# A change to a kernel

A Trainium2 kernel in raw Bass. Each change is traced through the code before it is run; then its result is given, and at the end why.

## The inputs

From the reference program:

~~~python
D_MODEL = 1024
BATCH = 1
SEQ = 512
DEPTH = 1
DEC_BATCH = 8
DEC_SEQ = 4
PAST_LEN = 4096
PAGE_SIZE = 128
MIX_WIDTH = D_MODEL
GROUP_W = MIX_WIDTH // 4
D_FF = 2816
NORM_EPS = 1e-6
A_CONV = 3
A_COLS = 3 * GROUP_W
B_CONV = 31
B_LN_EPS = 1e-5
B_COLS = 2 * GROUP_W
C_HEAD = 64
C_HEADS = GROUP_W // C_HEAD
C_DECAY_LORA = 32
C_A_LORA = 32
C_V_LORA = 16
C_G_LORA = 64
C_GN_EPS = 64e-5
C_COLS = 3 * GROUP_W + C_DECAY_LORA + C_A_LORA + C_G_LORA
POOL_WINDOWS = (2, 4, 8, 16)
POOL_GROUPS = len(POOL_WINDOWS)
POOL_GW = GROUP_W // POOL_GROUPS
POOL_BUF = max(POOL_WINDOWS) - 1
D_COLS = GROUP_W
IN_COLS = A_COLS + B_COLS + C_COLS + D_COLS
kernel_name = 'hymba_style_conv_rwkv7_pool_macaron_decoder_step'
~~~

The reference program's inputs, by name, type and shape:

~~~text
x_prompt: float32 [1, 512, 1024]
x_sample: float32 [8, 4, 1024]
state_conv_a: float32 [1, 8, 2, 256]
state_conv_b: float32 [1, 8, 30, 256]
state_shift_c: float32 [1, 8, 896]
state_wkv_c: float32 [1, 8, 4, 64, 64]
state_pool_d: float32 [1, 8, 15, 256]
ffn1_pre_g: float32 [1, 1024]
ffn1_post_g: float32 [1, 1024]
ffn1_w_gate: float32 [1, 1024, 2816]
ffn1_w_up: float32 [1, 1024, 2816]
ffn1_w_down: float32 [1, 2816, 1024]
mix_pre_g: float32 [1, 1024]
mix_post_g: float32 [1, 1024]
w_in: float32 [1, 1024, 2432]
w_out: float32 [1, 1024, 1024]
a_conv_w: float32 [1, 3, 256]
b_conv_w: float32 [1, 31, 256]
b_conv_b: float32 [1, 256]
b_ln_g: float32 [1, 256]
b_ln_b: float32 [1, 256]
c_mu: float32 [1, 896]
c_w0: float32 [1, 256]
c_w2: float32 [1, 32, 256]
c_a0: float32 [1, 256]
c_a2: float32 [1, 32, 256]
c_g2: float32 [1, 64, 256]
c_v0: float32 [0, 256]
c_v1: float32 [0, 256, 16]
c_v2: float32 [0, 16, 256]
c_k_k: float32 [1, 256]
c_k_a: float32 [1, 256]
c_r_k: float32 [1, 4, 64]
c_ln_g: float32 [1, 256]
c_ln_b: float32 [1, 256]
d_w: float32 [1, 4, 64, 64]
d_scale: float32 [1, 256]
ffn2_pre_g: float32 [1, 1024]
ffn2_post_g: float32 [1, 1024]
ffn2_w_gate: float32 [1, 1024, 2816]
ffn2_w_up: float32 [1, 1024, 2816]
ffn2_w_down: float32 [1, 2816, 1024]
~~~

## The kernel

This version passes the check below. Parts that the changes do not touch are left out, as marked.

~~~python
import numpy as np
from contextlib import ExitStack
import concourse.bass as bass
from concourse import mybir
F32 = mybir.dt.float32
F32R = mybir.dt.float32r
ALU = mybir.AluOpType
ACT = mybir.ActivationFunctionType
MUL, ADD, SUB = ALU.mult, ALU.add, ALU.subtract
P = 128
D = 1024
KD = D // P
# ... lines 13 to 21 left out
C = 64
# ... lines 23 to 41 left out
for _name, _k in (("ident", P), ("ones", P), ("hb", P), ("mask", C + P), ("lev", 6 * C), ("scan", N), ("cnt", 32),
# ... lines 43 to 53 left out
def constants():
    c = np.zeros((P, NCON), np.float32)
    s, t = np.arange(P)[:, None], np.arange(P)[None, :]
    c[:, CCOL["ident"]:][:, :P] = s == t
# ... lines 58 to 61 left out
    for n, b in enumerate(LEVELS):
        r, q = s % C, t[:, :C]
        near = (r // (2 * b) == q // (2 * b)) & (r // b != q // b)
        c[:, CCOL["lev"] + n * C:][:, :C] = near & (r < q if n == 0 else r > q) | (r == q)
# ... lines 66 to 81 left out
def program(nc, a, o):
    with ExitStack() as ctx:
        sems = {}
        def S(name):
            if name not in sems:
                sems[name] = ctx.enter_context(nc.semaphore(name))
            return sems[name]
# ... lines 89 to 155 left out
        nib = at("wkv", "nib", [2, 2, C])
# ... lines 157 to 161 left out
        tt_ = at("wkv", "tt", [2, 2, 2, C])
        tf = at("wkv", "tf", [2, 2, C])
        xx = at("wkv", "xx", [2, 2, C])
# ... lines 165 to 191 left out
        ps = ctx.enter_context(nc.psum_tensor("ps", [P, 8, 512], F32))
        def pair(n):
            return ps[:, 2 * n:2 * n + 2, 0:H]
        def C_(name, n=P, k=0, rows=P):
            return con[0:rows, CCOL[name] + k:CCOL[name] + k + n]
        def par_(name, k):
            return par[:, PCOL[name] + k:PCOL[name] + k + 1]
        ident, ones, hb = C_("ident"), C_("ones"), C_("hb")
# ... lines 200 to 211 left out
        def split_hi(act, u0, i, s, k, skip=0):
# ... lines 213 to 215 left out
            act.activation(wh[:, s % 4, 0:k, :], raw[:, s % RAW, 0:k, :], ACT.Copy
# ... lines 217 to 225 left out
        def product(pe, out, s, order, right_h, right_l, before=None, opens=True, closes=True, parts=(0, 1)):
# ... lines 227 to 245 left out
        def spread_root_pe(pe):
            pe.wait_ge(S("n_rec"), 1)
            for t in range(6):
                k, j = divmod(t, 3)
                wide = P if j < 2 else H - 2 * P
                last = pe.matmul(ps[:, 6 + k, P * j:P * j + wide], st[:, 2, t:t + 1].to_broadcast([P, P]),
                                 ident[:, P - wide:P], start=True, stop=True)
            last.then_inc(S("n_spread"), 1)
        def root_act(act):
            act.wait_ge(S("n_first"), 1)
            act.activation(st[:, 1, 0:6], st2[:, 0, 0:6], ACT.Sqrt, scale=1.0 / D, bias=C_("eps", 1)).then_inc(S("n_root"), 1)
        def rb_act(act):
            act.wait_ge(S("n_spread"), 1)
            act.activation(halves(rb[:]), pair(3), ACT.Copy).then_inc(S("n_rb"), 1)
# ... lines 260 to 278 left out
        def half_spread_pe(pe, n, h, second):
            pe.wait_ge(S("n_rec"), mark(n, h, second) + 1)
            src = st2[:, 3] if second else st[:, 2]
            for j in range(3):
                wide = P if j < 2 else H - 2 * P
                last = pe.matmul(ps[:, 4 + 2 * second + h, P * j:P * j + wide],
                                 src[:, 3 * h + j:3 * h + j + 1].to_broadcast([P, P]), ident[:, P - wide:P], start=True, stop=True)
            last.then_inc(S("n_spread"), 1)
        def half_root_act(act, n, h, second):
            if second:
                act.wait_ge(S("h_square"), 10 * (n // 2) + 5 * h + 5)
                act.activation(st2[:, 2, trio(h)], st2[:, 0, trio(h)], ACT.Sqrt, scale=1.0 / D, bias=C_("eps", 1)).then_inc(S("n_root"), 1)
            elif n == 3:
                act.wait_ge(S("n_sum"), mark(n, h) + 1)
                act.activation(st[:, 1, trio(h)], ps[:, h, 0:3], ACT.Sqrt, scale=1.0 / D, bias=C_("eps", 1)).then_inc(S("n_root"), 1)
# ... lines 294 to 296 left out
        def half_rb_act(act, n, h, second):
            act.wait_ge(S("n_spread"), mark(n, h, second) + 1)
            act.activation((rb if second else rbp)[:, part_of(h)], ps[:, 4 + 2 * second + h, 0:H], ACT.Copy,
# ... lines 300 to 385 left out
        def first_act(act):
            for k in range(KD):
                act.wait_ge(S(f"in_x{k}"), 16)
                act.activation(xh[:, k], x[:, k], ACT.Copy, scale=par_("g0", k)).then_inc(S("n_xh"), 1)
# ... lines 390 to 402 left out
        def high_act(act, n, h, k):
            c = part_of(h)
            act.wait_ge(S("h_x_new"), row(n, h, k) + 1 - KD)
            act.activation(xh[:, k, c], x[:, k, c], ACT.Copy, scale=par_(f"g{n + 1}", k)).then_inc(S("n_xh"), 1)
# ... lines 407 to 756 left out
        def steps(t, at_, pad):
            return t[..., at_:at_ + NB * (pad + NT)].rearrange("p (b c) -> p b c", c=pad + NT)[:, :, pad:]
        def comp(t):
            return t.rearrange("p (b c) -> p b c", c=NT)
        def pieces(dst, m, at_, pad):
            src = pair(in_pair(m))
            return ((dst[:, pad:pad + H], src[:, 0], rb[:, 0:H]), (dst[:, pad + H:pad + NP_], src[:, 1, 0:HP], rb[:, H:NP_]),
                    (steps(dst, at_, pad), comp(src[:, 1, HP:H]), comp(rb[:, NP_:N])))
# ... lines 765 to 806 left out
            z1 = zb[:, p, k:k + NP_]
            z2 = zb[:, p, 542:].rearrange("p (b c) -> p b c", c=34)[:, :, k:k + NT]
            y1, y2 = yb[:, p, 0:NP_], comp(yb[:, p, DT])
            if k == 0:
                eng.tensor_scalar(y1, z1, w, par_("bb", p), MUL, ADD)
                return eng.tensor_scalar(y2, z2, w, par_("bb", p), MUL, ADD)
            eng.scalar_tensor_tensor(y1, z1, w, y1, MUL, ADD)
            return eng.scalar_tensor_tensor(y2, z2, w, y2, MUL, ADD)
        def mixer_pool(pool):
            pool.wait_ge(S("in_sta"), 16)
            pool.wait_ge(S("n_rb"), 5)
            pool.wait_ge(S("h_x_new"), 2 * KD)
            z = lambda name, k, c: stap[:, SCOL[name]:SCOL[name] + 2 * NB * c].rearrange("p (i b c) -> p i b c", i=2, c=c)[:, k]
            pool.memset(pc[:, :, 0:1], 0.0)
            pool.tensor_copy(pc[:, :, 513:].rearrange("p i (b c) -> p i b c", c=5)[:, :, :, 0],
                             stap[:, 0:7 * NB].rearrange("p (i b) -> p i b", b=NB)).then_inc(S("pads"), 1)
            pool.memset(ub[:, :, 0:2], 0.0)
            pool.memset(zb[:, :, 0:30], 0.0)
            for i in range(2):
                pool.tensor_copy(ub[:, i, 514:].rearrange("p (b c) -> p b c", c=6)[:, :, 0:2], z("u", i, 2))
                last = pool.tensor_copy(zb[:, i, 542:].rearrange("p (b c) -> p b c", c=34)[:, :, 0:30], z("z", i, 30))
            last.then_inc(S("pads"), 1)
            in_out(pool, V1)
            s3 = so[:, 0:7 * (1 + NB)].rearrange("p (i c) -> p i c", i=7)
            pool.tensor_copy(s3[:, :, 0:1], pc[:, :, 512:513])
            pool.tensor_copy(s3[:, :, 1:], pc[:, :, 513:].rearrange("p i (b c) -> p i b c", c=5)[:, :, :, 4]).then_inc(S("so"), 1)
            pool.wait_ge(S("xm"), 7)
            pool.wait_ge(S("so"), 1)
            pool.memset(db[:, :, 0:15], 0.0)
            for i in range(2):
                last = pool.tensor_copy(db[:, i, 527:].rearrange("p (b c) -> p b c", c=19)[:, :, 0:15], z("d", i, 15))
            last.then_inc(S("pads"), 1)
            in_out(pool, DD1)
            pool.wait_ge(S("lora"), 6)
            pool.wait_ge(S("pads"), 3)
            pool.tensor_tensor(d1[:, :, 1:], db[:, :, 1:], db[:, :, :-1], ADD).then_inc(S("pool_d"), 1)
            pool.wait_ge(S("pool_d"), 1)
            pool.tensor_tensor(d2[:, :, 3:], d1[:, :, 3:], d1[:, :, 1:-2], ADD).then_inc(S("pool_d"), 1)
            pool.wait_ge(S("pool_d"), 2)
            pool.tensor_tensor(d1[:, 1, 7:], d2[:, 1, 7:], d2[:, 1, 3:-4], ADD).then_inc(S("pool_d"), 1)
            pool.wait_ge(S("pool_d"), 3)
            pool.tensor_tensor(d2[64:P, 1, 15:], d1[64:P, 1, 15:], d1[64:P, 1, 7:-8], ADD).then_inc(S("pool_d"), 1)
            do = Chain(pool, "pool_steps")
            pool.wait_ge(S("pool_d"), 4)
            pool.wait_ge(S("fac"), 2)
            pool.wait_ge(S("out_d"), OUT_D * 16)
            pool.wait_ge(S("out_a"), OUT_A * 16)
            in_out(pool, NIN - 1)
            do(pool.memset(sst[:], 0.0))
            pool.sem_inc(S("c_zero"), 1)
            for t in range(4):
                wkv_pool(pool, t, do)
        NSTAGE = 13
        HOPS = {0: "in0", 1: "u0", 2: "s0", 3: "in1", 4: "u1", 5: "s1", 6: "y"}
        BESIDE = {(0, 2): "q0", (0, 3): "q1", (0, 5): "q2", (0, 6): "q3", (0, 8): "q4", (0, 10): "q5", (0, 12): "q6",
                  (1, 1): "q7", (1, 3): "q8", (1, 5): "q9", (1, 7): "w2", (1, 9): "x0", (1, 11): "x1",
                  (2, 1): "w3", (2, 3): "y0", (2, 5): "y1", (2, 7): "y2", (2, 9): "y3",
                  (3, 11): "b_mean", (3, 12): "b_var"}
        RING = []
        for t in range(4):
            for s in range(NSTAGE):
                RING.append(("r", t, s))
                step = BESIDE.get((t, s), "none")
                if step[0] in "qx":
                    RING.append((step[0], int(step[1:])))
                if step in ("b_mean", "b_var"):
                    RING.append(("b", 0 if step == "b_mean" else 1))
        RING += [("spare",), ("b", 2)]
        def place(name):
            return RING.index(name)
        def bank(name, p):
            return ps[:, 2 * (place(name) % 2) + p]
        def left(pe, name, p):
            if name[0] == "r":
                pe.wait_ge(S(f"r{name[2]}"), 2 * name[1] + p + 1)
            elif name[0] == "q":
                pe.wait_ge(S(f"q{name[1]}"), p + 1)
            elif name[0] == "x":
                pe.wait_ge(S("q10"), name[1] + 1)
            else:
                pe.wait_ge(S(("b_cen", "b_dev", "b_norm")[name[1]]), (2, 1, 2)[name[1]])
        def freed(pe, name, p):
            n = place(name) - 2
            while n >= 0 and (RING[n][0] == "spare" or RING[n][0] == "x" and RING[n][1] != p):
                n -= 2
            if n >= 0:
                left(pe, RING[n], p)
        def freed_all(pe, k):
            for name in RING[-4:]:
                if place(name) % 2 == k and name[0] != "spare":
                    for p in range(2):
                        left(pe, name, p)
        def wait_job(eng, t, s, p):
            eng.wait_ge(S("job"), (t * NSTAGE + s) * 2 + p + 1)
        hp = [slice(0, 64), slice(64, P)]
        HC = "p (h c) -> p h c"
        def span(t, c):
            return slice(P * t + C * c, P * t + C * c + C)
        def keys(of, rows, p, t, c):
            return of[p][rows, 2 * P * t + P * c:2 * P * t + P * c + P]
        def rows(c):
            return hp[1 - c]
        def cols(c):
            return slice(C * (1 - c), C * (1 - c) + C)
        def wkv_pe(pe, t, s):
            tok_ = slice(P * t, P * t + P)
            def job(p):
                freed(pe, ("r", t, s), p)
                return bank(("r", t, s), p)
            for p in range(2):
                if s == 0:
                    b = job(p)
                    for c in range(2):
                        pe.transpose(b[:, P * c:P * c + P], keys(hk, slice(0, P), p, t, c), ident)
                    last = pe.transpose(b[:, 2 * P:3 * P], v[:, p, tok_], ident)
# ... lines 922 to 948 stand in the diff
                b = [job(h) for h in range(2)]
                for p in range(2):
                    for c in range(2):
                        at_ = (2 * p + 1 - c) * P
                        for h in range(2):
                            last = pe.matmul(b[h][:, at_:at_ + P].rearrange("p (a n) -> p a n", a=2), keys(sk, hp[h], p, t, c),
                                             ar[hp[h], p, :, span(t, c)], start=True, stop=True)
                last.then_inc(S("job"), 2)
            if s == 4:
                if t >= 2:
                    pe.wait_ge(S("c_u"), 2 * (t - 2) + 2)
                for p in range(2):
                    pe.wait_ge(S("ak"), 2 * t + 2)
                    pe.wait_ge(S("r0"), 2 * t + p + 1)
                    for h in range(2):
                        k = P * p + C * h
                        for c in range(2):
                            last = pe.matmul(ps[rows(c), 4 + t % 2, k:k + C], akb[hp[c], p, h], bv[hp[c], t % 2, p, 2, C * h:C * h + C],
                                             start=k == 0, stop=t == 0, skip_group_check=True)
                if t == 0:
                    last.then_inc(S("c_injob"), 1)
        def chain_pe(pe, t, hop):
            if hop == "none":
                return
            k = t % 2
            if hop in ("in0", "in1"):
                c = int(hop[2])
                ch = 2 * t + c
                if ch:
                    pe.wait_ge(S("c_s"), ch)
                    for p in range(2):
                        last = pe.matmul(ps[rows(c), 4 + k, P * p:P * p + P], ar[:, p, 0, span(t, c)], sst[:, (ch - 1) % 2, p],
                                         start=False, stop=True, skip_group_check=True)
                    last.then_inc(S("c_injob"), 1)
                    pe.wait_ge(S("dg"), 2 * t + c)
                    for p in range(2):
                        pe.matmul(ps[:, 6, P * p:P * p + P], dg[:, p, c], sst[:, (ch - 1) % 2, p], start=p == 0, stop=False,
                                  skip_group_check=True)
                if c == 1:
                    out_pe(pe, t, 0)
            elif hop in ("u0", "u1"):
                c = int(hop[1])
                pe.wait_ge(S("c_in"), 2 * t + c + 1)
                for p in range(2):
                    pe.wait_ge(S("r12"), 2 * t + p + 1)
                    for h in range(2):
                        q = P * p + C * h
                        last = pe.matmul(ps[rows(c), 4 + k, 256 + q:256 + q + C], tf[rows(c), p, h],
                                         rhs[rows(c), p, C * h:C * h + C], start=True, stop=True)
                last.then_inc(S("c_ujob"), 1)
            elif hop in ("s0", "s1"):
                c = int(hop[1])
                ch = 2 * t + c
                pe.wait_ge(S("uv"), t + 1)
                pe.wait_ge(S("c_u"), ch + 1)
                for p in range(2):
                    last = pe.matmul(ps[:, 6, P * p:P * p + P], bv[:, k, p, c], uv[:, k, p, c], start=ch == 0 and p == 0, stop=True,
                                     skip_group_check=True)
                last.then_inc(S("c_sjob"), 1)
            else:
                out_pe(pe, t, 1)
        def out_pe(pe, t, c):
            ch, k = 2 * t + c, t % 2
            if c == 0 and t:
                pe.wait_ge(S("y_out"), t)
            if c == 0:
                pe.wait_ge(S("r1"), 2 * t + 2)
            for p in range(2):
                own = slice(P * p + C * c, P * p + C * c + C)
                if ch:
                    pe.matmul(ps[:, 7, own], sst[:, (ch - 1) % 2, p], ar[:, p, 1, span(t, c)], start=p + c == 0, stop=False,
                              skip_group_check=True)
                for h in range(2):
                    last = pe.matmul(ps[hp[h], 7, own], uv[:, k, p, c, C * h:C * h + C], rbk[:, k, p, h, cols(c)],
                                     start=ch == 0 and p == 0, stop=True, skip_group_check=True)
            if c == 1:
                last.then_inc(S("c_yjob"), 1)
        def wkv_act(act, t, s):
            def done(p):
                wait_job(act, t, s, p)
                return bank(("r", t, s), p)
# ... lines 1030 to 1041 stand in the diff
            two = "p (a b) -> p a b"
            if hop in ("in0", "in1"):
                c = int(hop[2])
                act.wait_ge(S("c_injob"), 2 * t + c + 1)
                act.activation(rhs[rows(c)], ps[rows(c), 4 + k, 0:256].rearrange(two, a=2), ACT.Copy).then_inc(S("c_in"), 1)
            if hop in ("u0", "u1"):
                c = int(hop[1])
                act.wait_ge(S("c_ujob"), 2 * t + c + 1)
                act.activation(uv[rows(c), k, :, c], ps[rows(c), 4 + k, 256:512].rearrange(two, a=2), ACT.Copy).then_inc(S("c_u"), 1)
            if hop in ("s0", "s1"):
                ch = 2 * t + int(hop[1])
                act.wait_ge(S("c_sjob"), ch + 1)
                act.wait_ge(S("c_zero"), 1)
                for h in range(2):
                    dst = sst[hp[h], ch % 2, :, C * h:C * h + C] if ch < NC_ - 1 else sfin[hp[h]]
                    last = act.activation(dst, ps[hp[h], 6, 0:256].rearrange(two, a=2)[:, :, C * h:C * h + C], ACT.Copy)
                last.then_inc(S("c_s"), 1)
            if hop == "y":
                act.wait_ge(S("c_yjob"), t + 1)
                act.activation(yc[:, :, P * t:P * t + P], ps[:, 7, 0:256].rearrange(two, a=2), ACT.Copy).then_inc(S("y_out"), 1)
        def wkv_pool(pool, t, do):
            for s in range(NSTAGE):
                if s == 0:
                    pool.wait_ge(S("r0"), 2 * t + 2)
                    do(pool.tensor_copy(uv[0:64, t % 2, :, 0], bv[0:64, t % 2, :, 2]))
                    do(pool.tensor_copy(uv[64:P, t % 2, :, 1], bv[64:P, t % 2, :, 2]))
                    pool.sem_inc(S("uv"), 1)
                q_pool(pool, BESIDE.get((t, s), "none"), do)
            for c in range(2):
                if t or c:
                    if t:
                        pool.wait_ge(S("c_s"), 2 * t)
                    for p in range(2):
                        do(pool.tensor_scalar(dg[:, p, c], ident, pend[:, p, 2 * t + c:2 * t + c + 1], None, MUL))
                    pool.sem_inc(S("dg"), 1)
        def wkv_dve(dve, t, s, fill):
            def done(p):
                wait_job(dve, t, s, p)
                return bank(("r", t, s), p)
            if s == 1:
                quads = "p (i c w k) -> p i c w k"
                ick = "p i (c k) -> p i c k"
                def part(h):
                    return done(h).rearrange(quads, i=2, c=2, w=2)
                def own(c, kind):
                    two = ps[hp[c if kind == "b" else 1 - c], 2 * (place(("r", t, 1)) % 2):2 * (place(("r", t, 1)) % 2) + 2]
                    return two.rearrange("p h (i c w k) -> p h i c w k", i=2, c=2, w=2)[:, :, :, c, 0]
                hik = "p i h k -> p h i k"
                strict = C_("mask", C).unsqueeze(1).unsqueeze(1)
                upto = C_("mask", P, C).rearrange(HC, h=2).unsqueeze(1).to_broadcast([P, 2, 2, C])
                wait_job(dve, t, s, 1)
                for c in range(2):
                    dve.tensor_tensor(nib[hp[c]].rearrange(hik), own(c, "b"), strict[hp[c]].to_broadcast([64, 2, 2, C]), MUL).then_inc(S("near"), 1)
                four = "p i h k -> p (i h) k"
                dve.wait_ge(S("near"), 2 * t + 2)
                dve.tensor_tensor(nib[:].rearrange(four), nib[:].rearrange(four), C_("idc", C).unsqueeze(1).to_broadcast([P, 4, C]), ADD
                                  ).then_inc(S("unit"), 1)
                dve.wait_ge(S("unit"), t + 1)
                dve.tensor_tensor(tt_[:, :, 1], nib[:], C_("lev", C).unsqueeze(1).unsqueeze(1).to_broadcast([P, 2, 2, C]), MUL).then_inc(S("tt1"), 1)
                for c in range(2):
                    r = hp[1 - c]
                    dve.tensor_tensor(akb[r].rearrange(hik), own(c, "k"), strict[r].to_broadcast([64, 2, 2, C]), MUL).then_inc(S("ak"), 1)
                for h in range(2):
                    dve.tensor_tensor(rbk[:, t % 2, :, h].rearrange(ick, c=2), part(h)[:, :, :, 1], upto, MUL).then_inc(S("r1"), 1)
# ... lines 1106 to 1114 stand in the diff
        def wait_q(eng, s, p):
            eng.wait_ge(S("q_job"), 2 * s + p + 1)
        def sample(of, p, k):
            return of[p][:, 2 * NP_ + NS * k:2 * NP_ + NS * k + NS]
        def q_pe(pe, step):
            hp = [slice(0, 64), slice(64, P)]
            def job(s, p):
                freed(pe, ("q", s), p)
                return bank(("q", s), p)
            for p in range(2):
                if step == "q0":
                    b = job(0, p)
                    for k, src in enumerate((v[:, p, DT], sample(hk, p, 0))):
                        pe.transpose(b[0:NS, P * k:P * k + P], src, ident)
                    for k, src in enumerate((v[:, p, DT], sample(hk, p, 1))):
                        last = pe.matmul(b[NS:2 * NS, P * k:P * k + P], src, ident, start=True, stop=True)
                    last.then_inc(S("q_job"), 1)
                if step in ("q1", "q2"):
                    h = int(step[1]) - 1
                    b = job(1 + h, p)
                    for k in range(2):
                        last = pe.matmul(b[0:NS, 64 * k:64 * k + 64].rearrange("p (a b) -> p a b", a=2), sample(sk, p, k)[hp[h]],
                                         ar[hp[h], p, :, DT], start=True, stop=True)
                    last.then_inc(S("q_job"), 1)
                if step == "q3":
                    b = job(3, p)
                    pe.wait_ge(S("in_s0"), 16)
                    for h in range(2):
                        for n in range(NB):
                            own = slice(NP_ + NT * n, NP_ + NT * n + NT)
                            last = pe.matmul(b[hp[h], 0:2 * NS].rearrange("p (k t) -> p k t", k=2)[:, :, NT * n:NT * n + NT],
                                             s0t[hp[h], p, n], ar[hp[h], p, :, own], start=True, stop=True)
                    last.then_inc(S("q_job"), 1)
                if step == "q4":
                    b = job(4, p)
                    pe.wait_ge(S("q_lev"), p + 1)
                    for h in range(2):
                        last = pe.matmul(b[0:NS, NS * h:NS * h + NS], qnlv[0:NS, 0, p, h], ident[0:NS, 0:NS], start=True, stop=True)
                    last.then_inc(S("q_job"), 1)
                if step == "q5":
                    b = job(5, p)
                    pe.wait_ge(S("q4"), p + 1)
                    for h in range(2):
                        last = pe.matmul(b[0:NS, NS * h:NS * h + NS], qnlv[0:NS, 1, p, h], qtt[0:NS, p, 0, h], start=True, stop=True)
                    last.then_inc(S("q_job"), 1)
                if step == "q6":
                    b = job(6, p)
                    pe.wait_ge(S("q5"), p + 1)
                    for h in range(2):
                        last = pe.matmul(b[0:NS, NS * h:NS * h + NS], qxx[0:NS, p, h], qtt[0:NS, p, 1, h], start=True, stop=True)
                    last.then_inc(S("q_job"), 1)
                if step == "q7":
                    b = job(7, p)
                    pe.wait_ge(S("q3"), p + 1)
                    pe.wait_ge(S("q2"), p + 1)
                    pe.wait_ge(S("q0"), p + 1)
                    pe.matmul(b[0:NS, 0:P], qs0[:, p, 0], ident, start=True, stop=False)
                    for h in range(2):
                        last = pe.matmul(b[0:NS, C * h:C * h + C], qakr[0:NS, p, h, 0], qbkv[0:NS, p, 0, C * h:C * h + C],
                                         start=False, stop=h == 1)
                    last.then_inc(S("q_job"), 1)
                if step == "q8":
                    b = job(8, p)
                    pe.wait_ge(S("q7"), p + 1)
                    for h in range(2):
                        last = pe.matmul(b[0:NS, C * h:C * h + C], qtt[0:NS, p, 1, h], qrhs[0:NS, p, C * h:C * h + C],
                                         start=True, stop=True)
                    last.then_inc(S("q_job"), 1)
                if step == "q9":
                    b = job(9, p)
                    pe.wait_ge(S("q8"), p + 1)
                    for h in range(2):
                        out = b[hp[h], 0:NS]
                        pe.matmul(out, qtu[0:NS, p, C * h:C * h + C], qnrb[0:NS, p, h, 1], start=True, stop=False)
                        last = pe.matmul(out, qbkv[0:NS, p, 0, C * h:C * h + C], qakr[0:NS, p, h, 1], start=False, stop=True)
                    last.then_inc(S("q_job"), 1)
            if step[0] == "x":
                p = int(step[1])
                freed(pe, ("x", p), p)
                b = bank(("x", p), p)
                for h in range(2):
                    pe.wait_ge(S("ex"), 2 * p + h + 1)
                    last = pe.matmul(b[hp[h], 0:NB * C], qbkv[0:2 * NS, p, 1, C * h:C * h + C], ex[2 * p + h][0:2 * NS],
                                     start=True, stop=True)
                last.then_inc(S("q_job"), 1)
            if step == "b_mean":
# ... lines 1201 to 1205 left out
                for p in range(2):
                    for n in range(2):
                        last = pe.matmul(bank(("b", 0), n)[:, 0:H], ones, yb[:, p, n * H:n * H + H], start=p == 0, stop=p == 1)
                last.then_inc(S("b_mean"), 1)
            if step == "b_var":
# ... lines 1211 to 1213 left out
                for t in range(5):
                    for p in range(2):
                        last = pe.matmul(bank(("b", 1), 0)[:, t:t + 1], tmp2[:, p, tok(t)], ones[:, 0:1], start=p == 0, stop=p == 1)
                last.then_inc(S("b_sum"), 1)
            if step == "b_root":
# ... lines 1219 to 1221 left out
                for t in range(4):
                    pe.matmul(bank(("b", 2), 0)[:, tok(t)], st[:, 2, t:t + 1].to_broadcast([P, P]), ident, start=True, stop=True)
                pe.matmul(bank(("b", 2), 1)[:, 0:NS], st[:, 2, 4:5].to_broadcast([P, P]), ident[:, P - NS:P], start=True, stop=True
                          ).then_inc(S("b_spread"), 1)
        def q_act(act, step):
# ... lines 1227 to 1238 left out
            for p in range(2):
                if step == "q0":
                    wait_q(act, 0, p)
                    act.activation(qbkv[0:2 * NS, p], bank(("q", 0), p)[0:2 * NS, 0:2 * P].rearrange("p (k c) -> p k c", k=2), ACT.Copy
                                   ).then_inc(S("q0"), 1)
                if step == "q3":
                    wait_q(act, 3, p)
                    act.activation(qs0[:, p], bank(("q", 3), p)[:, 0:2 * NS].rearrange("p (k t) -> p k t", k=2), ACT.Copy).then_inc(S("q3"), 1)
                if step == "q5":
                    wait_q(act, 5, p)
                    act.activation(qxx[0:NS, p], bank(("q", 5), p)[0:NS, 0:2 * NS].rearrange(TWO, h=2), ACT.Copy).then_inc(S("q5"), 1)
                if step == "q7":
                    wait_q(act, 7, p)
                    act.activation(qrhs[0:NS, p], bank(("q", 7), p)[0:NS, 0:P], ACT.Copy).then_inc(S("q7"), 1)
                if step == "q8":
                    wait_q(act, 8, p)
                    act.activation(qtu[0:NS, p], bank(("q", 8), p)[0:NS, 0:P], ACT.Copy).then_inc(S("q8"), 1)
# ... lines 1256 to 1258 left out
            if step == "b_var":
                act.wait_ge(S("b_sum"), 1)
                act.activation(st[:, 1, 0:5], bank(("b", 1), 0)[:, 0:5], ACT.Sqrt, scale=1.0 / G, bias=C_("eps", 1, 1)).then_inc(S("b_dev"), 1)
        def spread_samples(pool, n, rows, src):
            sel = con[rows, CCOL["bsel"]:CCOL["bsel"] + 8].unsqueeze(2).to_broadcast([NS, NB, C])
            return pool.tensor_tensor(ex[n][rows].rearrange("p (b c) -> p b c", c=C), src.unsqueeze(1).to_broadcast([NS, NB, C]), sel, MUL)
# ... lines 1265 to 1276 left out
        def q_dve(dve, step):
# ... lines 1278 to 1281 left out
            for p in range(2):
                if step in ("q1", "q2"):
                    h = int(step[1]) - 1
                    wait_q(dve, 1 + h, p)
                    mask = C_("smask", 64, rows=NS).rearrange("p (k c) -> p k c", k=2)
                    for w in range(2):
                        last = dve.tensor_tensor(qnak[0:NS, p, h, w], bank(("q", 1 + h), p)[0:NS, 64 * w:64 * w + 64].rearrange(
                            "p (k c) -> p k c", k=2), mask, MUL)
                    last.then_inc(S(step), 1)
                if step == "q2":
                    dve.wait_ge(S("q2"), p + 1)
                    for k in range(2):
                        last = dve.tensor_tensor(qnlv[0:NS, k, p], qnrb[0:NS, p, :, 0],
                                                 C_("slev", NS, k * NS, NS).unsqueeze(1).to_broadcast([NS, 2, NS]), MUL)
                    last.then_inc(S("q_lev"), 1)
                if step == "q4":
                    wait_q(dve, 4, p)
                    idb = C_("ident", NS, rows=NS).unsqueeze(1).to_broadcast([NS, 2, NS])
                    dve.tensor_tensor(qtt[0:NS, p, 1], qnlv[0:NS, 0, p], idb, ADD)
                    dve.tensor_tensor(qtt[0:NS, p, 0], bank(("q", 4), p)[0:NS, 0:2 * NS].rearrange(TWO, h=2), idb, ADD).then_inc(S("q4"), 1)
                if step == "q6":
                    wait_q(dve, 6, p)
                    dve.wait_ge(S("q4"), p + 1)
                    dve.tensor_tensor(qtt[0:NS, p, 1], bank(("q", 6), p)[0:NS, 0:2 * NS].rearrange(TWO, h=2), qtt[0:NS, p, 1], ADD
                                      ).then_inc(S("q6"), 1)
                if step == "q9":
                    wait_q(dve, 9, p)
                    dve.wait_ge(S("q3"), p + 1)
                    dve.tensor_tensor(yc[:, p, DT], bank(("q", 9), p)[:, 0:NS], qs0[:, p, 1], ADD).then_inc(S("q9"), 1)
                if step == ("x0", "x1")[p]:
                    wait_q(dve, 10, p)
                    for n in range(NB):
                        last = dve.scalar_tensor_tensor(s0t[:, p, n], s0t[:, p, n], pend[:, p, NC_ + n:NC_ + n + 1],
                                                        bank(("x", p), p)[:, C * n:C * n + C], MUL, ADD)
                    last.then_inc(S("q10"), 1)
            if step == "b_root":
                dve.wait_ge(S("b_spread"), 1)
                for p in range(2):
                    g = par_("bg", p)
                    dve.scalar_tensor_tensor(yb[:, p, 0:NP_], bank(("b", 2), 0), g, yb[:, p, 0:NP_], MUL, MUL)
                    dve.scalar_tensor_tensor(yb[:, p, DT], bank(("b", 2), 1)[:, 0:NS], g, yb[:, p, DT], MUL, MUL).then_inc(S("b_norm"), 1)
# ... lines 1323 to 1331 left out
        def split_y_hi(act, n):
            act.activation(xh[:, Y_ORDER[n]], y32[Y_ORDER[n]], ACT.Copy).then_inc(S("y_hi"), 1)
# ... lines 1334 to 1440 left out
        def spread_pe(pe, big, small, p):
            for t in range(5):
                out, right = (ps[:, big, tok(t)], ident) if t < 4 else (ps[:, small, 0:NS], ident[:, P - NS:P])
                for h in range(2):
                    c = (p * 5 + t) * 2 + h
                    last = pe.matmul(out[C * h:C * h + C], st[:, 2, c:c + 1].to_broadcast([P, C]), right, start=True, stop=True)
            return last
        def mixer_act(act):
            for m in range(3, NIN + 2):
# ... lines 1450 to 1454 left out
                if m == 19:
                    for p in range(2):
                        act.wait_ge(S("d_map"), p + 1)
                        act.activation(halves(yd[:, p]), pair(2 + p), ACT.Copy, scale=par_("ds", p)).then_inc(S("d_out_y"), 1)
# ... lines 1459 to 1470 left out
                if m == 7:
                    for p in range(2):
                        act.wait_ge(S("lora"), 4 + p + 1)
                        act.activation(halves(gg[:, p]), pair(2 + p), ACT.Copy).then_inc(S("lora_out"), 1)
# ... lines 1475 to 1505 left out
            act.activation(st[:, 1, 0:20], ps[:, 4, 0:20], ACT.Sqrt, scale=1.0 / C, bias=C_("eps", 1, 2)).then_inc(S("c_root"), 1)
# ... lines 1507 to 1519 left out
        def mixer_dve(dve):
# ... lines 1521 to 1591 left out
            for m in range(2, NIN + 2):
# ... lines 1593 to 1627 left out
                if m == 7:
                    for p in range(2):
                        dve.wait_ge(S("lora_out"), p + 1)
                        do(dve.tensor_tensor_scan(ll[:, p], C_("scan", N), bt[:, p], 0.0, MUL, ADD))
                        dve.tensor_tensor(bt[:, p], ll[:, p], bt[:, p], SUB)
                        l1, l2 = ll[:, p, 0:NP_].rearrange("p (k c) -> p k c", c=C), comp(ll[:, p, DT])
                        dve.tensor_tensor(kh[:, p, 0:NP_].rearrange("p (k c) -> p k c", c=C),
                                          l1[:, :, C - 1:C].to_broadcast([P, NC_, C]), l1, SUB)
                        dve.tensor_tensor(comp(kh[:, p, DT]), l2[:, :, NT - 1:NT].to_broadcast([P, NB, NT]), l2, SUB
# ... lines 1637 to 1856 left out
~~~

## The check

Each version is built for the chip and then run in the instruction-level simulator with its race detector on. The run must end, and the outputs must be finite and agree with the reference within bounds. A version can fail by a data race, a semaphore race, a deadlock, NaN or inf, wrong values, a read of memory that it has not written, or a refusal by the build. The simulator fills memory that was never written with NaN and refuses most reads of bytes that still belong to an earlier tile.

## Change 1, to the kernel above

~~~diff
--- before.py
+++ after.py
@@ -922,27 +922,32 @@
                 elif s == 1:
                     continue
                 elif s == 2:
-                    b = job(p)
-                    pe.wait_ge(S("tt1"), t + 1)
+                    if p == 0:
+                        b = job(0)
+                        pe.wait_ge(S("tt1"), t + 1)
                     for h in range(2):
                         for c in range(2):
-                            last = pe.matmul(b[hp[c], C * h:C * h + C], tt_[hp[c], p, 1, h], ident[hp[c], C * c:C * c + C],
+                            last = pe.matmul(b[hp[c], P * p + C * h:P * p + C * h + C], tt_[hp[c], p, 1, h], ident[hp[c], C * c:C * c + C],
                                              start=True, stop=True)
                 elif s % 2:
-                    pe.wait_ge(S(f"r{s - 1}"), 2 * t + p + 1)
-                    b = job(p)
+                    if p == 0:
+                        pe.wait_ge(S(f"r{s - 1}"), 2 * t + 2)
+                        b = job(0)
                     for h in range(2):
                         for c in range(2):
-                            last = pe.matmul(b[hp[c], C * h:C * h + C], nib[hp[c], p, h], tt_[hp[c], p, 0, h], start=True, stop=True)
+                            last = pe.matmul(b[hp[c], P * p + C * h:P * p + C * h + C], nib[hp[c], p, h], tt_[hp[c], p, 0, h],
+                                             start=True, stop=True)
                 else:
-                    pe.wait_ge(S(f"r{s - 1}"), 2 * t + p + 1)
-                    b = job(p)
+                    if p == 0:
+                        pe.wait_ge(S(f"r{s - 1}"), 2 * t + 2)
+                        b = job(0)
                     for h in range(2):
+                        at_ = 2 * P * p + C * h
                         if s < 12:
                             for c in range(2):
-                                pe.matmul(b[hp[c], C * h:C * h + C], tt_[hp[c], p, 1, h], xx[hp[c], p, h], start=True, stop=True)
+                                pe.matmul(b[hp[c], at_:at_ + C], tt_[hp[c], p, 1, h], xx[hp[c], p, h], start=True, stop=True)
                         for c in range(2):
-                            last = pe.matmul(b[hp[c], P + C * h:P + C * h + C], xx[hp[c], p, h], tt_[hp[c], p, 1, h],
+                            last = pe.matmul(b[hp[c], P + at_:P + at_ + C], xx[hp[c], p, h], tt_[hp[c], p, 1, h],
                                              start=True, stop=True)
                 last.then_inc(S("job"), 1)
             if s == 1:
@@ -1030,12 +1035,17 @@
             for p in range(2):
                 if s == 0:
                     act.activation(bv[:, t % 2, p].rearrange("p a b -> p (a b)"), done(p)[:, 0:3 * P], ACT.Copy).then_inc(S("r0"), 1)
-                if s == 2:
-                    act.activation(tt_[:, p, 0], done(p)[:, 0:P].rearrange(HC, h=2), ACT.Copy).then_inc(S("r2"), 1)
-                if s in (4, 6, 8, 10):
-                    act.activation(tt_[:, p].rearrange("p k h c -> p (k h c)"), done(p)[:, 0:2 * P], ACT.Copy).then_inc(S(f"r{s}"), 1)
-                if s == 12:
-                    act.activation(tf[:, p], done(p)[:, P:2 * P].rearrange(HC, h=2), ACT.Copy).then_inc(S("r12"), 1)
+            if s >= 2 and s % 2 == 0:
+                wait_job(act, t, s, 1)
+                both = bank(("r", t, s), 0)
+            if s == 2:
+                act.activation(tt_[:, :, 0].rearrange("p i h c -> p i (h c)"), both[:, 0:2 * P].rearrange("p (i n) -> p i n", i=2), ACT.Copy
+                               ).then_inc(S("r2"), 2)
+            if s in (4, 6, 8, 10):
+                act.activation(tt_[:].rearrange("p i k h c -> p (i k h c)"), both, ACT.Copy).then_inc(S(f"r{s}"), 2)
+            if s == 12:
+                act.activation(tf[:].rearrange("p i h c -> p i (h c)"), both.rearrange("p (i k n) -> p i k n", i=2, k=2)[:, :, 1], ACT.Copy
+                               ).then_inc(S("r12"), 2)
         yc = ar[:, :, 0, :]
         def chain_act(act, t, hop):
             k = t % 2
@@ -1106,9 +1116,9 @@
                 fill(2 if t else 3)
             elif s % 2:
                 l = s // 2
-                for p in range(2):
-                    dve.tensor_tensor(xx[:, p], done(p)[:, 0:P].rearrange(HC, h=2),
-                                      C_("lev", C, l * C).unsqueeze(1).to_broadcast([P, 2, C]), MUL).then_inc(S(f"r{s}"), 1)
+                wait_job(dve, t, s, 1)
+                dve.tensor_tensor(xx[:].rearrange("p i h c -> p (i h) c"), bank(("r", t, s), 0)[:, 0:2 * P].rearrange("p (a c) -> p a c", a=4),
+                                  C_("lev", C, l * C).unsqueeze(1).to_broadcast([P, 4, C]), MUL).then_inc(S(f"r{s}"), 2)
                 fill(2 if t else 3)
         DT = slice(NP_, N)
         TWO = "p (h c) -> p h c"
~~~

### Trace

1. The hunks in order.
- `wkv_pe`: ring jobs s>=2 write both pairs p=0,1 into one bank, `job(0)`. Pair p sits at column `P*p` (s=2, odd s) or `2*P*p` (even s>=4). Waits on `r{s-1}` become `2*t+2`, once. `job` still gains 1 per p.
- `wkv_act`: one ACTIVATE per s in 2, 4..12, after `wait_job(...,1)`, writing `tt_` or `tf`; `r{s}` gains 2.
- `wkv_dve`: one `tensor_tensor` per odd s>=3 into `xx`; `r{s}` gains 2.
- s=0, s=1, the q, x and b jobs, `freed` and `left` keep their code.

2. Are the columns consistent? For s=2 and odd s, column is 128p+64h+c, so 256 columns. The s=2 reader splits 0:2P as i=2, n=128 into `tt_[:, :, 0]`, which matches. The DVE reader views 0:256 as a=4 with a=2p+h, equal to `p (i h) c` of `xx`; `lev` is broadcast to 4. For even s, columns are 256p+128k+64h+c. `tt_` is [2,2,2,C] in the same order, and all 512 fp32 columns (one 2 KiB bank) are written at s=4..10. At s=12 only k=1 is written and only `[:, :, 1]` is read, so nothing unwritten is read. These layouts close.

3. Does `start=True` for p=1 harm p=0's results? Every matmul here is a complete group. The Trainium skill's PSUM page says that the first-matmul flag clears bits over the bank and quadrants, not data. Since nothing accumulates later, finished data stays.

4. Can the row halves collide? c=0 reads rows 0:64 and writes partitions 0:64, and c=1 does the same with 64:128. The writes stay in different quadrants. Closed.

5. Semaphore counts. At t=1, s=4 ACT waits `job` >= (13+4)*2+2=36, meaning both p parts finished. Then `r4` goes from 2 to 4. PE at s=5 waits `r4` >= 2*1+2=4. At t=0 it waits 2, at t=3 it waits 8. `chain_pe` waits `r12` >= 2t+p+1, which an increment by 2 covers. No waiter precedes its producer, so no cycle appears.

6. Overwrites in SBUF. ACT rewrites `tt_` after both parts of the job that read it; DVE rewrites `xx` at s+2 after `job` of s+2, behind the s+1 reads in PE order. `tf` is still gated as before by the chain. Closed.

7. The bank handover changes most: jobs s>=2 no longer call `job(1)`, hence no longer wait for the previous user of the p=1 bank. But `freed(pe, name, 1)` of a later two-bank job still looks only at `place - 2` and finds such an r job. Its `left` waits for the reader of bank 0 (or 2), not for whoever last read bank 1 (or 3). Does another order cover each such case?

Places: r(0,0)=0, r(0,1)=1, r(0,2)=2, q0=3, r(0,3)=4, q1=5, r(0,4)=6, r(0,5)=7, q2=8, r(0,6)=9, q3=10, r(0,7)=11, r(0,8)=12, q4=13, r(0,9)=14, r(0,10)=15, q5=16, r(0,11)=17, r(0,12)=18, q6=19, r(1,0)=20, r(1,1)=21, q7=22, r(1,2)=23, r(1,3)=24, q8=25, r(1,4)=26, r(1,5)=27, q9=28; x0=33, r(1,10)=34, x1=36; r(2,s)=38+s; r(3,0)=51.

8. Bank 1 (even places).
- r(0,0) read by ACT, then q2: it waits `r4` >= 2, a later ACT instruction. Ordered by the ACT FIFO.
- q3 read by ACT at (0,6), then q5: `r9` follows `r8`, a later ACT instruction if ACT takes its steps in ring order. Ordered.
- q5 (ACT), then r(1,0): `r12` by ACT. Ordered.
- q7 (ACT), then q9: q8's own wait `q7` >= 2 covers it.
- q9 (DVE), then x1: `r10` follows `r9`, later on DVE. Ordered.
- x1, then r(2,0): waits `q10` >= 2 directly.
- r(2,0), then r(3,1): far apart and behind later ACT work.

9. Bank 3 (odd places). q1 (DVE) then q4: `r7`, by DVE. q4 then q6: `r11`, by DVE. q6 then r(1,1): direct. q8 (ACT) then r(2,1): `r12`, by ACT. r(2,1) (DVE) then r(3,0): `r11`, by DVE. These close. Left over: r(1,1) at 21, whose bank 3 is next written by q8 p=1 at 25.

10. r(1,1), p=1. DVE reads it in `dve.tensor_tensor(rbk[:, t % 2, :, h]..., part(h)...)` with h=1, which raises `r1` to 4. PE then does r(1,2), calling only `job(0)`: `freed` gives n=21, wait `r1` >= 2*1+0+1=3, so the h=1 read may be outstanding. It also waits `tt1` >= 2, raised before both `r1` instructions. Formerly `job(1)` here waited `r1` >= 4.
r(1,3) waits `r2` >= 4 (ACT) and `q7` >= 1. q8 p=1: n=23 is r(1,2), wait `r2` >= 4, plus `q7` >= 2, both from ACT. It then writes `b[0:NS, ...]` in bank 3, partitions 0:32, which the DVE read covers.

11. Does any other PE wait bring in `r1` >= 4? `out_pe` waits `r1` >= 2t+2 for the chain's t. Hop u0 needs `r12` of its t, so the chain of t=1 cannot run before ring t=1 reaches s=12; beside (1,3) it is t=0 and waits only 2. `ak` >= 4 is waited at s=4, after q8, and precedes `r1` anyway. `r3` >= 4, which would carry DVE's order, is also waited at r(1,4). ACT's r(1,2) copy waits only `job`. No printed line orders the read and the write. Lines 1227 to 1238 are left out and could hold an ACT wait.

12. Is the same hole at t=0? q0 at 3 has r(0,1) at n=1, waits `r1` >= 2: closed. At t=3 bank 1 of r(3,1) meets no later ring writer.

13. Weighing: layouts, counts and buffers hold. The one fault is bank 3: the DVE read of r(1,1) against the q8 p=1 matmul. After `r1`=3 just one DVE instruction remains, while PE must still do r(1,2), r(1,3) and q8 p=0, so values would probably come out right by timing. A detector that judges by ordering still sees a read and a write that nothing orders. Forecast: a data race on PSUM.

Verdict before the run: it fails with a data race (chance of passing: 23 in 100).

### Result

The version failed with a data race.

~~~text
PsumBankConflict: PSUM bank conflict (core 0): PE WRITE(ps) and the earlier DVE READ(ps) both use PSUM bank 3, partitions 0-31, and nothing orders them: the earlier instruction is DVE instruction #575 and engine PE is only synchronized with DVE instructions through #574.
Prior Instruction I-9320 : DVE TensorTensor wait:S[job]>=30 out=[dt.float32@rbk_79_set+640:[[1024, 128], [256, 2], [1, 128]]] in=[dt.float32@ps_set+1600:[[4096, 128], [128, 4], [1, 64]], dt.float32@con_set+448:[[1741, 128], [0, 2], [1, 128]]] op=AluOpType.mult  update:S[r1]++1
Current Instruction I-3944 :  PE Matmult wait:S[q7]>=2 out=[dt.float32@ps_set+1536:[[4096, 32], [1, 64]]] in=[dt.float32@qrhs_93_set+128:[[256, 32], [1, 64]], dt.float32@qtt_94_set+192:[[256, 32], [1, 32]]] start_tensor_calc=True stop_tensor_calc=True tile_size=(32, 32) tile_position=(0, 0) 
~~~

## Trying a fix

Step 10 found it: DVE #575, waiting `job` >= 30 = (13+1)*2+1+1, is r(1,1)'s h=1 bank 3 read; the PE write waiting `q7` >= 2 is q8 p=1. `job` must also await bank 1 or 3's previous user for every shared job.

~~~diff
--- before.py
+++ after.py
@@ -913,4 +913,6 @@
             def job(p):
                 freed(pe, ("r", t, s), p)
+                if s >= 2:
+                    freed(pe, ("r", t, s), 1)
                 return bank(("r", t, s), p)
             for p in range(2):
~~~

At r(1,2) the added wait is `r1` >= 4, so PE is ordered after the h=1 read before q8. The same wait at every shared job makes the handover through `place - 2` hold for both banks. The waits now precede the p=0 matmuls, which could close a cycle, but each awaited reader needs only jobs already issued. No increment or layout changes. A fault hidden behind this first one, or in left-out lines, is the remaining risk. Chance of passing: 88 in 100.

The patched version passed the check.

The run confirms that the added order removes the reported conflict; the patched version was not run on a chip. It cures the fault but adds more order than needed. "for every shared job" is too strong: steps 8 and 9 find the other successions that they list closed, so of those r(1,2) alone needed it. They do not list r(3,0) before `("b", 0)`, both in bank 3, and the waits of `b_mean` stand in left-out lines. Other shared jobs whose predecessor two places back used both banks now also await the reader of a bank they do not write. Where that predecessor is itself shared, the added wait asks for nothing new, since one instruction raises its semaphore by 2. A wait at `q8`, p=1, would also serve.

## Why change 1 failed

For a later job, `freed` waits only for the reader of the job two ring places back (further back only past a `spare` place or an `x` job of the other p). That orders both banks if that job used both, or itself waited for the earlier user of the bank it left alone; otherwise another order must cover the unused bank, such as an earlier place in the same reader's queue, as in steps 8 and 9. Before the change, the `job(1)` call of r(1,2) made that wait.

The Trainium skill's PSUM page says that two engines in one bank and quadrant at once raise `PSUM_COLLISION`. The hazard is real on a chip. Whether the two accesses would ever overlap in time is not run.

The trace in hindsight. Step 10 decided it, after step 7 had asked whether `freed` still guards the second bank. The bank successions of steps 8 and 9 agree with `RING`.

The first result settles step 11's doubt: neither the left-out ACT lines nor the chain hops carry the order. Step 11's placing of the chain beside (1,3) leans on scheduling code not printed, and step 13's remark that values would probably survive by timing is a guess, not run. The patched version passed with the missing wait restored, as steps 7 and 10 lead one to expect.

To carry over. When some jobs of a shared bank ring stop using one of their two banks, check that the "previous user" lookup still covers the bank they left alone; list each bank's real successive users and find the wait, with any queue order it relies on, that puts every reader before the next writer.
